# A change to a kernel

A Trainium2 kernel in Tile. Each change is traced through the code before it is run; then its result is given, and at the end why.

## The inputs

From the reference program:

~~~python
D_MODEL = 1024
BATCH = 1
SEQ = 2048
DEPTH = 1
GRID_W = 64
CTX_LEN = 256
N_HEADS = 8
N_KV_HEADS = 2
HEAD_DIM = 64
KV_GROUP = N_HEADS // N_KV_HEADS
ATTN_WIDTH = N_HEADS * HEAD_DIM
KV_WIDTH = N_KV_HEADS * HEAD_DIM
WINDOW = 128
BLOCK = 128
ROPE_THETA = 10000.0
POOL_WINDOWS = (2, 4, 8, 16)
N_POOL_GROUPS = 4
POOL_WIDTH = D_MODEL - ATTN_WIDTH
POOL_GROUP_DIM = POOL_WIDTH // N_POOL_GROUPS
MIX_WIDTH = ATTN_WIDTH + POOL_WIDTH
IN_COLS = ATTN_WIDTH + 2 * KV_WIDTH + POOL_WIDTH
N_EXPERTS = 64
TOP_K = 8
N_EXPERT_GROUPS = 8
EXPERTS_PER_GROUP = N_EXPERTS // N_EXPERT_GROUPS
TOPK_GROUPS = 4
D_EXPERT = 256
D_SHARED = 256
ROUTED_SCALE = 2.5
EXPERT_BLOCK = 128
EPS = 1e-6
kernel_name = "hybrid_window_gqa_pool_moe_dit_layer"
F32 = jnp.float32
_drawn_inputs = setup_inputs
def setup_inputs(seed: int = 0) -> dict:
    key = jax.random.key(seed)
    ks = jax.random.split(key, 24)
    D, L = D_MODEL, DEPTH
    def nrm(k, shape, scale):
        return jax.random.normal(k, shape, F32) * scale
    return {
        "x": nrm(ks[0], (BATCH, SEQ, D), 1.0),
        "c": nrm(ks[1], (BATCH, D), 1.0),
        "ctx": nrm(ks[2], (BATCH, CTX_LEN, D), 1.0),
        "c_ctx": nrm(ks[3], (D,), 1.0),
        "w_ada": nrm(ks[4], (L, D, 6 * D), 0.5 * D ** -0.5),
        "b_ada": nrm(ks[5], (L, 6 * D), 0.02),
        "norm1_g": 1.0 + nrm(ks[6], (L, D), 0.05),
        "norm2_g": 1.0 + nrm(ks[7], (L, D), 0.05),
        "w_in": nrm(ks[8], (L, D, IN_COLS), D ** -0.5),
        "attn_sink": nrm(ks[9], (L, N_HEADS), 0.5),
        "pool_w": nrm(ks[10], (L, N_POOL_GROUPS, POOL_GROUP_DIM, POOL_GROUP_DIM), POOL_GROUP_DIM ** -0.5),
        "pool_scale": 1.0 + nrm(ks[11], (L, POOL_WIDTH), 0.1),
        "w_out": nrm(ks[12], (L, MIX_WIDTH, D), MIX_WIDTH ** -0.5),
        "w_router": nrm(ks[13], (L, D, N_EXPERTS), D ** -0.5),
        "router_bias": nrm(ks[14], (L, N_EXPERTS), 0.01),
        "w_gate": nrm(ks[15], (L, N_EXPERTS, D, D_EXPERT), D ** -0.5),
        "w_up": nrm(ks[16], (L, N_EXPERTS, D, D_EXPERT), D ** -0.5),
        "w_down": nrm(ks[17], (L, N_EXPERTS, D_EXPERT, D), D_EXPERT ** -0.5),
        "ws_gate": nrm(ks[18], (L, D, D_SHARED), D ** -0.5),
        "ws_up": nrm(ks[19], (L, D, D_SHARED), D ** -0.5),
        "ws_down": nrm(ks[20], (L, D_SHARED, D), D_SHARED ** -0.5),
        "final_g": 1.0 + nrm(ks[21], (D,), 0.05),
    }
def setup_inputs(seed=0):
    import zlib
    import numpy as np
    out = dict(_drawn_inputs(seed))
    spreads = {}
    factors = {'attn_sink': 8.0}
    for name, (base, spread) in spreads.items():
        noise = np.random.default_rng([zlib.crc32(name.encode()), seed]).standard_normal(out[name].shape)
        drawn = base * np.exp(spread * noise) if base else spread * noise
        out[name] = __import__('jax').numpy.asarray(drawn.astype(out[name].dtype))
    for name, factor in factors.items():
        out[name] = (out[name] * factor).astype(out[name].dtype)
    return out
~~~

## The kernel

This version passes the check below. Parts that the changes do not touch are left out, as marked.

~~~python
import functools
from contextlib import ExitStack
import numpy as np
import concourse.bass as bass
import concourse.tile as tile
from concourse import mybir
from concourse._compat import with_exitstack
F32 = mybir.dt.float32
F32R = mybir.dt.float32r
BF = mybir.dt.bfloat16
I32 = mybir.dt.int32
AF = mybir.ActivationFunctionType
# ... lines 13 to 16 left out
P = 128
D = 1024
# ... lines 19 to 36 left out
RAWS = 6
# ... lines 38 to 58 left out
    before = np.broadcast_to((g[None, :] < g[:, None]).astype(f).reshape(1, 64), (P, 64))
# ... lines 60 to 78 left out
def layer(ctx: ExitStack, tc, a, rope, cpack, out, stop=99):
    nc = tc.nc
    V, G, A, T, SY = nc.vector, nc.gpsimd, nc.scalar, nc.tensor, nc.sync
    x = a["x"][0]
    dp = ctx.enter_context(tc.tile_pool(name="dscr", bufs=1, space=DRAM))
# ... lines 84 to 93 left out
    const = ctx.enter_context(tc.tile_pool(name="const", bufs=1))
# ... lines 95 to 111 left out
    def init_tables(pool):
        zero = pool.tile([P, D], F32, name="raw")
# ... lines 114 to 120 left out
    def split(hi, lo, src, E=V):
        return (A.activation(hi, src, AF.Copy),
                E.tensor_tensor(lo, src, hi.bitcast(F32), op=OP.subtract))
    def mm3(ps, lh, ll, rh, rl, first=True, last=True):
        T.matmul(ps, lh, rh, start=first, stop=False)
        T.matmul(ps, lh, rl, start=False, stop=False)
        T.matmul(ps, ll, rh, start=False, stop=last)
    def rstd_of(pool, ssq, tag=""):
# ... lines 129 to 138 left out
        for _ in range(3):
# ... lines 140 to 150 left out
    def wait_for(later, earlier):
        tc.add_manual_dep(later.ins, earlier.ins.name, mybir.DependencyInfo(
            mybir.DependencyClass.Sync, mybir.DependencyReason.DATA), reason="room on the queues")
    def by_chunk(ap):
        return ap.rearrange("p (q c) -> p c q", c=8)
    def norm_mod(pool, small, xt, am, bm, name, E=G, store=None, bufs=1, chunked=False):
# ... lines 157 to 159 left out
        if store is not None:
# ... lines 161 to 169 left out
    with ExitStack() as ph:
        wp = ph.enter_context(tc.tile_pool(name="p_w", bufs=1))
        hp = ph.enter_context(tc.tile_pool(name="p_h", bufs=1))
        qp = ph.enter_context(tc.tile_pool(name="p_pool", bufs=1))
        sp = ph.enter_context(tc.tile_pool(name="p_s", bufs=1))
        small = ph.enter_context(tc.tile_pool(name="p_small", bufs=2))
        pq = ph.enter_context(tc.tile_pool(name="p_q", bufs=2, space=PSUM))
        pt = ph.enter_context(tc.tile_pool(name="p_t", bufs=3, space=PSUM))
        pm = ph.enter_context(tc.tile_pool(name="p_m", bufs=1, space=PSUM))
# ... lines 179 to 182 left out
        A.activation(cs, craw, AF.Exp, scale=-1.0)
# ... lines 184 to 191 left out
        def load_x(src):
            xt = hp.tile([P, D], F32, name="xt", bufs=2)
            SY.dma_start(xt, src)
            return xt
        def token_tile(xt, am_, bm_, E=G):
            h = norm_mod(hp, small, xt, am_, bm_, "h", E)
            hh, hl = [], []
            for u in range(2):
# ... lines 200 to 202 left out
                hi = hp.tile([P, 4, P], F32R, name="hh", bufs=4)
                lo = sp.tile([P, 4, P], F32R, name="hl", bufs=4)
                split(hi, lo, ps)
                hh += [hi[:, k] for k in range(4)]
                hl += [lo[:, k] for k in range(4)]
            return hh, hl
        def store_kv(ps_k, ps_v, t0, rp):
# ... lines 210 to 214 left out
            for r in range(2):
                if rp is None:
# ... lines 217 to 225 left out
        with tc.tile_pool(name="p_early", bufs=1, side="right") as ep:
# ... lines 227 to 237 left out
            for m, n in enumerate((2, 3, 0, 1)):
# ... lines 239 to 241 left out
                for j0 in range(0, 8, 2):
                    wa = ep.tile([P, 2, 512], F32, name="wa", bufs=6)
                    SY.dma_start(wa, wada[:, j0:j0 + 2, sl])
                    hi, lo = wih[:, j0:j0 + 2, c0:c0 + 512], wil[:, j0:j0 + 2, c0:c0 + 512]
                    split(hi, lo, wa, G if j0 == 2 else V)
                    for j in range(2):
                        jj = j0 + j
                        T.matmul(ps[:4, :512], cs4[:, :, jj], hi[:, j], start=(jj == 0), stop=False)
                        T.matmul(ps[:4, :512], cs4[:, :, jj], lo[:, j], start=False, stop=(jj == 7))
# ... lines 251 to 256 left out
                half = slice((n % 2) * 512, (n % 2) * 512 + 512)
                for r in range(2):
                    pb = pt.tile([P, 512], F32, name="tr")
                    T.matmul(pb, both[:, r:r + 1].to_broadcast([4, P]), mr, start=True, stop=True)
                    if n >= 2:
                        V.scalar_tensor_tensor((am, amc)[r][:, half], pb, 1.0, ng[:, half], op0=OP.add, op1=OP.mult)
                    else:
                        A.activation((bm, bmc)[r][:, half], pb, AF.Copy)
# ... lines 265 to 280 left out
        with tc.tile_pool(name="p_late", bufs=1, reuse_waits="tile", side="right") as lp:
# ... lines 282 to 322 left out
            def wout_prep(k):
                raw = lp.tile([P, D], F32, name="raw")
                SY.dma_start(raw, a["w_out"][0, k * P:(k + 1) * P, :])
                if k < 4:
                    G.tensor_tensor(raw, raw, g1, op=OP.mult)
                else:
                    for n in range(2):
                        ps = pm.tile([P, 512], F32, name="pp")
                        T.matmul(ps, pwT[:, k - 4, :], raw[:, n * 512:(n + 1) * 512], start=True, stop=True)
                        V.tensor_tensor(raw[:, n * 512:(n + 1) * 512], ps, g1[:, n * 512:(n + 1) * 512],
                                        op=OP.mult)
                hi = lp.tile([P, D], F32R, name="whi")
                lo = lp.tile([P, D], F32R, name="wlo")
                split(hi, lo, raw)
                SY.dma_start(WOd[:, 0, k], hi.bitcast(F32))
                SY.dma_start(WOd[:, 1, k], lo.bitcast(F32))
            def fold_prep():
                pw = lp.tile([P, 4, P], F32, name="raw")
# ... lines 341 to 353 left out
            def pool_sums(ch):
                E = V if ch == 8 else G
                lo, hi, src, o = chunk(ch)
                ln = src.shape[2]
                pw[ch] = qp.tile([P, 4, 280], F32, name="pw", bufs=1)
                for g in range(4):
                    cur = src[:, g, :]
# ... lines 361 to 372 left out
                    assert a0 <= o and a1 >= o + hi - lo
            def pool_diff(ch):
                lo, hi, src, o = chunk(ch)
                n = hi - lo
                sm = pw.pop(ch)
                for h in range(2):
# ... lines 379 to 381 left out
                    for g in range(2):
                        V.scalar_tensor_tensor(d[:, g, :n], sm[:, 2 * h + g, o:o + n], 1.0 / WINDOWS[2 * h + g],
                                               src[:, 2 * h + g, o:o + n], op0=OP.mult, op1=OP.subtract)
                    for edge, c0, p0 in ((0, 0, 0), (8, 8, n - 8)):
                        if ch == edge:
                            ic = cst[:, C_EDGE:C_EDGE + 64].rearrange("p (g c) -> p g c", g=4)[:, gs, c0:c0 + 8]
                            V.tensor_tensor(d[:, :, p0:p0 + 8], sm[:, gs, o + p0:o + p0 + 8], ic, op=OP.mult)
                            V.tensor_tensor(d[:, :, p0:p0 + 8], d[:, :, p0:p0 + 8],
                                            src[:, gs, o + p0:o + p0 + 8], op=OP.subtract)
                    split(do[:, 0, :, :n], do[:, 1, :, :n], d[:, :, :n])
                    SY.dma_start(Dd[:, :, gs, lo:hi], do[:, :, :, :n].bitcast(F32))
# ... lines 393 to 463 left out
    def route(i, h2, idt, hT, wr, rb, small, pst, psm, tag):
# ... lines 465 to 474 left out
        A.activation(sc, pl[:, :NE], AF.Exp, scale=-1.0)
# ... lines 476 to 508 left out
    def dispatch(i, sel, gt, cum, small, psm, tag):
# ... lines 510 to 529 left out
        si = small.tile([P, 8], I32, name="si")
        V.tensor_scalar(si, s8, -1.0, None, op0=OP.add)
# ... lines 532 to 536 left out
        for k in range(8):
            st = G.indirect_dma_start(out=TAB, in_=pay[:, k, :], in_offset=None,
                                      out_offset=bass.IndirectOffsetOnAxis(ap=si[:, k:k + 1], axis=0))
# ... lines 540 to 542 left out
    with ExitStack() as ph:
        ep = ph.enter_context(tc.tile_pool(name="a_e", bufs=1, reuse_waits="tile", side="right"))
        vp_ = ph.enter_context(tc.tile_pool(name="a_vw", bufs=1, reuse_waits="tile", side="right"))
        es_ = ph.enter_context(tc.tile_pool(name="a_es", bufs=1, reuse_waits="tile", side="right"))
        ev = ph.enter_context(tc.tile_pool(name="a_ev", bufs=1, reuse_waits="tile", side="right"))
        np_ = ph.enter_context(tc.tile_pool(name="a_nm", bufs=2, reuse_waits="tile"))
        tp_ = ph.enter_context(tc.tile_pool(name="a_th", bufs=1, reuse_waits="tile"))
        wps = [ph.enter_context(tc.tile_pool(name="a_w%d" % n, bufs=1, reuse_waits="tile")) for n in range(2)]
        vp = ph.enter_context(tc.tile_pool(name="a_v", bufs=1, reuse_waits="tile"))
        lp = ph.enter_context(tc.tile_pool(name="a_l", bufs=1, reuse_waits="tile"))
        small = ph.enter_context(tc.tile_pool(name="a_small", bufs=2, reuse_waits="tile"))
        pss = ph.enter_context(tc.tile_pool(name="a_ss", bufs=2, space=PSUM, reuse_waits="tile"))
        pst = ph.enter_context(tc.tile_pool(name="a_t", bufs=2, space=PSUM, reuse_waits="tile"))
        psm = ph.enter_context(tc.tile_pool(name="a_m", bufs=2, space=PSUM, reuse_waits="tile"))
# ... lines 557 to 590 left out
        live = {}
# ... lines 592 to 596 left out
        def scores(i, kv):
# ... lines 598 to 604 left out
            for j in range(4):
# ... lines 606 to 612 left out
                V.tensor_tensor_reduce(pj[:, :nk], ss[:, CTX:CTX + nk], mk, scale=-HD ** -0.5,
                                       scalar=nsink[:, h:h + 1], op0=OP.add, op1=OP.min,
                                       accum_out=nm[:, j:j + 1])
                A.activation(pj[:, :nk], pj[:, :nk], AF.Exp, bias=nm[:, j:j + 1], scale=-1.0,
                             accum_out=den[:, j:j + 1])
                pr.append(pj)
# ... lines 619 to 623 left out
            for j in range(4):
                A.activation(pr[j][:, :nk], pr[j][:, :nk], AF.Copy, scale=den[:, j:j + 1])
            live[i][kv] = pr
        def values(i, kv):
            vw, nl = live[i]["v"], live[i]["qk"][2]
            if kv == 0:
                live[i]["at"] = (vp.tile([P, 4, P], F32R, name="ath", bufs=2),
                                 vp.tile([P, 4, P], F32R, name="atl", bufs=2))
# ... lines 632 to 645 left out
            lo = tp_.tile([64, 4, P], F32, name="pvl", bufs=2)
            A.activation(lo, pv[64:128], AF.Copy)
            af = tp_.tile([P, 2, P], F32, name="af", bufs=2)
            for r in range(2):
                V.tensor_tensor(af[64 * r:64 * r + 64], pv[0:64, r::2, :], lo[:, r::2, :], op=OP.add)
# ... lines 651 to 657 left out
                lh, ll = (dw[:, 0, k], dw[:, 1, k]) if k < 4 else (ath[:, k - 4], atl[:, k - 4])
                kk = (k + 4) % 8
                mm3(po, lh, ll, wo[n][0][:, kk], wo[n][1][:, kk], k == 0, k == 7)
            tail["add"] = V.tensor_tensor(xt[:, sl], po, xt[:, sl], op=OP.add)
            if n == 1:
                late = i >= NT - 2
                h2 = norm_mod(lp, small, xt, am, bm, *(("xt", V) if i == NT - 1 else ("h2", V if late else G)),
                              (A if late else SY, ACC[i * P:(i + 1) * P, :]), 2 if i == NT - 1 else 1, True)
                (G if late else SY).dma_start(X2[i * P:(i + 1) * P, :], h2)
                live[i]["h2"] = h2
        def routed(i):
            hT = tp_.tile([P, 8, P], F32, name="hT")
            h2 = live.pop(i)["h2"]
            return route(i, h2, ident, hT, wr, rb, small, pst, psm, "mm")
        scores(0, 0)
        for u in (1, 0):
            for n in range(2):
                for m in range(2):
                    wo_in = G.dma_start(wo[n][m][:, 4 * u:4 * u + 4],
                                        WOd[:, m, 4 * u:4 * u + 4, n * 512:n * 512 + 512])
                    wait_for(wo_in, tail["q"])
        SY.dma_start(wr, a["w_router"][0].rearrange("(p k) e -> p k e", p=P))
        SY.dma_start(rb, bcast(a["router_bias"]))
        scores(0, 1)
        for i in range(NT + 1):
            if i + 2 < NT:
                with tc.issue_after(wo_in.ins) if i == 0 else ExitStack():
                    load_qk(i + 2)
            if i + 1 < NT:
                load_v(i + 1)
            if i < NT:
                load_dx(i)
            if i < NT:
                for u in range(2):
                    values(i, u)
                    if i:
                        project(i - 1, u)
                    if i + 1 < NT:
                        scores(i + 1, u)
                    if i >= 2:
                        if u == 0:
                            sg_ = routed(i - 2)
                        else:
                            cum = dispatch(i - 2, *sg_, cum, small, psm, "mm")
            else:
                project(NT - 1, 0)
                project(NT - 1, 1)
        cumc = const.tile([P, NE], BF, name="cumc")
        V.tensor_copy(cumc, cum)
    if stop <= 2:
        return scr
    wgu = (a["w_gate"][0], a["w_up"][0])
    with ExitStack() as ph:
        rawp = ExitStack()
        rp_ = rawp.enter_context(tc.tile_pool(name="m_raw", bufs=1, reuse_waits="tile", side="right"))
        wp = ph.enter_context(tc.tile_pool(name="m_w", bufs=1, reuse_waits="tile"))
        xp = ph.enter_context(tc.tile_pool(name="m_x", bufs=1, reuse_waits="tile"))
        wp2 = ph.enter_context(tc.tile_pool(name="m_w2", bufs=1, reuse_waits="tile"))
        yp = ph.enter_context(tc.tile_pool(name="m_y", bufs=1, reuse_waits="tile"))
        gp = ph.enter_context(tc.tile_pool(name="m_g", bufs=1, reuse_waits="tile"))
        small = ph.enter_context(tc.tile_pool(name="m_small", bufs=3, reuse_waits="tile"))
        psg = ph.enter_context(tc.tile_pool(name="m_pg", bufs=3, space=PSUM, reuse_waits="tile"))
# ... lines 720 to 765 stand in the diff
        def fetch(rows, load):
            xs = []
            for b in range(0, rows, P):
                r = min(P, rows - b)
                xg = gp.tile([P, D], F32R, name="xg", bufs=5)
                xs.append((xg, b, r, load(xg.bitcast(F32), b, r)))
            return xs
        lastx = []
        def transpose_x(xs):
            rows = sum(r for _, _, r, _ in xs)
            parts = []
            for name in ("xh", "xl"):
                if rows <= 256:
                    t = xp.tile([P, 8, 256], F32R, name=name, bufs=3)
                    parts.append([t[:, :4], t[:, 4:]])
                else:
                    parts.append([xp.tile([P, 4, 512], F32R, name=name, bufs=3) for _ in range(2)])
            xh, xl = parts
            def step(xg, b, r, done, u):
                tp = xg.bitcast(F32).rearrange("p (k t) -> p k t", k=8)[:, 4 * u:4 * u + 4, :]
                if not done:
                    tr = pst.tile([P, 4, P], F32R, name="tr")
                    for k in range(4):
                        T.transpose(tr[:, k, :r], xg[:r, (4 * u + k) * P:(4 * u + k + 1) * P], identr[:r, :r])
                    tp = tr.bitcast(F32)[:, :, :r]
                lastx[:] = [split(xh[u][:, :, b:b + r], xl[u][:, :, b:b + r], tp)[1]]
            return (xh, xl), [functools.partial(step, *x, u) for x in xs for u in range(2)]
        def ffn1(rows, xh, xl, gu, steps=()):
            steps = list(steps)
            each = -(-len(steps) // 4)
            def some():
                for _ in range(min(each, len(steps))):
                    steps.pop(0)()
            hh = [yp.tile([P, 512], F32R, name="fhh", bufs=4) for _ in range(2)]
            hl = [yp.tile([P, 512], F32R, name="fhl", bufs=4) for _ in range(2)]
            if rows >= 256:
                sgs = []
                for u in range(2):
                    for f in range(2):
                        ps_ = psg.tile([P, 512], F32, name="g")
                        fs = slice(f * P, (f + 1) * P)
                        for k in range(8):
                            w = gu[u][k // 4]
                            mm3(ps_[:, :rows], w[:, 0, k % 4, fs], w[:, 1, k % 4, fs],
                                xh[k // 4][:, k % 4, :rows], xl[k // 4][:, k % 4, :rows], k == 0, k == 7)
                        some()
                        if u == 0:
                            sg = yp.tile([P, 512], F32, name="sg", bufs=2)
                            A.activation(sg[:, :rows], ps_[:, :rows], AF.Silu)
                            sgs.append(sg)
                        else:
                            V.tensor_tensor(sgs[f][:, :rows], ps_[:, :rows], sgs[f][:, :rows], op=OP.mult)
                            split(hh[f][:, :rows], hl[f][:, :rows], sgs[f][:, :rows])
            else:
                for b in range(0, rows, P):
                    r = min(P, rows - b)
                    pg = psg.tile([P, 2, DE], F32, name="g")
                    for u in range(2):
                        for k in range(8):
                            w = gu[u][k // 4]
                            mm3(pg[:r, u], xh[k // 4][:, k % 4, b:b + r], xl[k // 4][:, k % 4, b:b + r],
                                w[:, 0, k % 4], w[:, 1, k % 4], k == 0, k == 7)
                    sg = yp.tile([P, 512], F32, name="sg", bufs=2)
                    sv = sg[:r, :DE]
                    A.activation(sv, pg[:r, 0], AF.Silu)
                    V.tensor_tensor(sv, pg[:r, 1], sv, op=OP.mult)
                    tp = pst.tile([P, 4, P], F32, name="tr")
                    for f in range(2):
                        T.transpose(tp[:, f, :r], sg[:r, f * P:(f + 1) * P], ident[:r, :r])
                    for f in range(2):
                        split(hh[f][:, b:b + r], hl[f][:, b:b + r], tp[:, f, :r])
            while steps:
                some()
            return hh, hl
        def ffn2(rows, hh, hl, wd, put):
            for b in range(0, rows, P):
                r = min(P, rows - b)
                y = [None]
                for n in range(2):
                    py = psy.tile([P, 512], F32, name="y")
                    for f in range(2):
                        mm3(py[:r], hh[f][:, b:b + r], hl[f][:, b:b + r], wd[f][0][:, n * 512:(n + 1) * 512],
                            wd[f][1][:, n * 512:(n + 1) * 512], f == 0, f == 1)
                    put(b, r, n, py, y)
        def units(rows):
            if rows <= 512:
                return [(0, rows)]
            w = 256 if rows <= 640 else 384
            return [(0, w), (w, rows - w)]
        TV = TAB.rearrange("(e p b) t -> e p (b t)", e=NE, p=P)
        def gather(xg, idx):
            G.indirect_dma_start(out=xg, out_offset=None, in_=X2,
                                 in_offset=bass.IndirectOffsetOnAxis(ap=idx, axis=0))
        def scatter(y, idx):
            G.indirect_dma_start(out=ACC, out_offset=bass.IndirectOffsetOnAxis(ap=idx, axis=0),
                                 in_=y, in_offset=None, compute_op=OP.add)
# ... lines 862 to 868 stand in the diff
                return True
            return load
        def run(work, between, at):
            flat = []
            for si, (raw, us) in enumerate(work):
# ... lines 874 to 883 stand in the diff
            xt[0], steps = transpose_x(xs.pop(0))
            for step in steps:
                step()
            between(0)
            between(1)
            for n, (si, ui, nu, rows, load, put) in enumerate(flat):
                at(n, len(flat))
                flush = at(n + 1, len(flat), True)
                if flush:
                    behind()
                steps = []
                if n and n + 1 < len(flat):
                    xt[n + 1], steps = transpose_x(xs.pop(n + 1))
# ... lines 897 to 905 stand in the diff
                if n + 2 < len(flat):
# ... lines 907 to 917 stand in the diff
                    behind = lambda: None
            behind()
        def shared_put(o):
            def put(b, r, n, py, y):
                if n == 0:
                    y[0] = yp.tile([P, D], F32, name="yo", bufs=2)
                A.activation(y[0][:, n * 512:(n + 1) * 512], py, AF.Copy)
                if n == 1:
                    scatter(y[0], tok[:, (o + b) // P:(o + b) // P + 1])
            return put
        eo_k = const.tile([1, NE], I32, name="eok")
        nov = const.tile([1, 1], I32, name="nov")
        ovt = const.tile([1, 2, 192], I32, name="ovt")
        THR = dp.tile([P, 192], F32, name="THR")
        def sort_experts(sp, cum):
            ec = sp.tile([NE, 68 + 192], F32, name="ec")
            SY.dma_start(ec, cpack[:NE, C_ECOL:C_ECOL + 260])
            item = ec[:, 68:]
            pc = psy.tile([P, 512], F32, name="y")
            T.matmul(pc[:NE, :NE], onesb[:, :NE], cum, start=True, stop=True)
            pc2 = psy.tile([P, 512], F32, name="y")
            T.matmul(pc2[:NE, 0:1], cum, onesb[:, 0:1], start=True, stop=True)
            cv = sp.tile([NE, 2], F32, name="cv")
            V.tensor_copy(cv[:, 0:1], pc2[:NE, 0:1])
            V.tensor_copy(cv[:, 1:2], ec[:, 64:65])
            eq = sp.tile([NE, NE], F32, name="meq")
            V.scalar_tensor_tensor(eq, pc[:NE, :NE], cv[:, 0:1], ec[:, :NE], op0=OP.is_equal, op1=OP.mult)
            rank = sp.tile([NE, 1], F32, name="rank")
            oh = sp.tile([NE, NE], F32, name="oh")
            V.scalar_tensor_tensor(oh, pc[:NE, :NE], cv[:, 0:1], eq, op0=OP.is_gt, op1=OP.add, accum_out=rank)
            V.tensor_scalar(oh, item[:, :NE], rank, None, op0=OP.is_equal)
            po = psy.tile([P, 512], F32, name="y")
            T.matmul(po[:1, :NE], ec[:, 64:65], oh, start=True, stop=True)
            eo = sp.tile([1, NE], I32, name="eo")
            V.tensor_copy(eo, po[:1, :NE])
            ps = psy.tile([P, 512], F32, name="y")
            T.matmul(ps[:NE, 0:2], oh, cv, start=True, stop=True)
            cj = sp.tile([NE, 2], F32, name="cj")
            V.tensor_copy(cj, ps[:NE, 0:2])
            nb = sp.tile([NE, 1], I32, name="nb")
            V.tensor_scalar(nb, cj[:, 0:1], 127.0, None, op0=OP.add)
            V.tensor_scalar(nb, nb, 7, None, op0=OP.logical_shift_right)
            nv = sp.tile([NE, 1], F32, name="nv")
            V.tensor_tensor(nv, nb, ec[:, 66:67], op=OP.subtract)
            ov = sp.tile([NE, 1], F32, name="ov")
            V.scalar_tensor_tensor(ov, cj[:, 0:1], ec[:, 65:66], nv, op0=OP.is_gt, op1=OP.mult)
            ovb = sp.tile([NE, 1], BF, name="ovb")
            V.tensor_copy(ovb, ov)
            pv = psy.tile([P, 512], F32, name="y")
            T.matmul(pv[:NE, 0:1], tri[:NE, :NE], ovb, start=True, stop=True)
            T.matmul(pv[:NE, 1:2], onesb[:NE, :NE], ovb, start=True, stop=True)
            st = sp.tile([NE, 2], F32, name="st")
            V.tensor_copy(st, pv[:NE, 0:2])
            V.tensor_copy(nov, st[0:1, 1:2])
            en = sp.tile([NE, 1], F32, name="en")
            V.tensor_tensor(en, st[:, 0:1], ov, op=OP.add)
            aw = sp.tile([NE, 192], F32, name="aw")
            V.tensor_scalar(aw, item, st[:, 0:1], None, op0=OP.is_ge)
            V.scalar_tensor_tensor(aw, item, en, aw, op0=OP.is_lt, op1=OP.mult)
            vals = sp.tile([NE, 2], F32, name="vals")
            V.tensor_tensor(vals[:, 0:1], ec[:, 66:67], st[:, 0:1], op=OP.subtract)
            V.scalar_tensor_tensor(vals[:, 1:2], vals[:, 0:1], -float(P), ec[:, 65:66], op0=OP.mult, op1=OP.add)
# ... lines 980 to 984 left out
            V.tensor_tensor(ovt[:, 1, :], pb[:1, 0:192], item[0:1], op=OP.add)
            thw = sp.tile([NE, P], F32, name="thw")
            V.tensor_copy(thw, vals[:, 1:2].to_broadcast([NE, P]))
            pth = psy.tile([P, 512], F32, name="y")
            T.matmul(pth[:, 0:192], thw, aw, start=True, stop=True)
            itb = sp.tile([P, 192], F32, name="itb")
            SY.dma_start(itb, cpack[:, C_ITEM:C_ITEM + 192])
            V.scalar_tensor_tensor(itb, itb, -float(P), pth[:, 0:192], op0=OP.mult, op1=OP.add)
            SY.dma_start(THR, itb)
            V.tensor_copy(eo_k, eo)
        rt = ExitStack()
        late = {}
        def between(part):
            if part == 0:
                rp = rt.enter_context(tc.tile_pool(name="m_route", bufs=1, reuse_waits="tile"))
                wr = yp.tile([P, 8, NE], F32, name="fhh", bufs=4)
                SY.dma_start(wr, a["w_router"][0].rearrange("(p k) e -> p k e", p=P))
                rb = rp.tile([P, NE], F32, name="rb")
                SY.dma_start(rb, bcast(a["router_bias"]))
                late["r"] = rp, wr, rb
                late["cum"] = cumc
            if part == 2:
                with tc.tile_pool(name="m_sort", bufs=1, reuse_waits="tile") as sp:
                    sort_experts(sp, late["cum"])
                return
            rp, wr, rb = late["r"]
            i = NT - 2 + part
            h2 = gp.tile([P, D], F32R, name="xg", bufs=5)
            SY.dma_start(h2.bitcast(F32), X2[i * P:(i + 1) * P, :])
            hT = yp.tile([P, D], F32, name="yo", bufs=2).rearrange("p (k t) -> p k t", k=8)
            sel = route(i, h2, identr, hT, wr, rb, rp, pst, psy, "y")
            late["cum"] = dispatch(i, *sel, late["cum"], rp, psy, "y")
            if part == 1:
                cumf = const.tile([P, NE], BF, name="cumc2")
                V.tensor_copy(cumf, late["cum"])
                late["cum"] = cumf
                rt.close()
        def expert_of(j):
            with tc.issue_after(last[0].ins) if last else ExitStack():
                return SY.value_load(eo_k[0:1, j:j + 1], min_val=0, max_val=NE - 1)
        tabs = {}
        def table(n):
            if n < len(order):
                nb = -(-CAPS[order[n]] // P)
                tabs[n] = small.tile([P, 5, 2], F32, name="tb", bufs=8)
                last[:] = [SY.dma_start(tabs[n][:, :nb], TV[bass.ds(expert_of(order[n]), 1)]
                                        .rearrange("o p b -> p (o b)")[:, :2 * nb])]
        def slot(n, j):
            def raw():
                if n == 0:
                    for m in range(3):
                        table(m)
                e = expert_of(j)
                r = raw_weights(wgu[0][bass.ds(e, 1)].rearrange("o (p c) f -> p (o c) f", p=P),
                                wgu[1][bass.ds(e, 1)].rearrange("o (p c) f -> p (o c) f", p=P),
                                a["w_down"][0][bass.ds(e, 1)].rearrange("o (c p) f -> p (o c) f", p=P))
                table(n + 3)
                return r
            us = []
            for o, w in units(CAPS[j]):
                def load(xg, b, r, o=o, n_=n):
                    gather(xg[:r], tabs[n_][:r, (o + b) // P, 0:1].bitcast(I32))
                def put(b, r, n, py, y, o=o, n_=n):
# ... lines 1048 to 1054 stand in the diff
                        scatter(y[0][:r], tabs[n_][:r, q, 0:1].bitcast(I32))
                us.append((w, load, put))
            return raw, us
        order = []
        for j in range(NE // 2):
            order += [j, NE - 1 - j]
        def overflow(sp):
            n_ov = nc.values_load(nov[0:1, 0:1], min_val=0, max_val=192)
            with tc.For_i(0, n_ov, 1) as it:
                e = SY.value_load(ovt[0:1, 0, bass.ds(it, 1)], min_val=0, max_val=NE - 1)
                q = SY.value_load(ovt[0:1, 1, bass.ds(it, 1)], min_val=0, max_val=15)
                tb = sp.tile([P, 2], F32, name="otb")
                SY.dma_start(tb, TV[bass.ds(e, 1)].rearrange("o p (b t) -> p (o b) t", t=2)[:, bass.ds(q, 1), :]
                             .rearrange("p b t -> p (b t)"))
                th = sp.tile([P, 1], F32, name="oth")
                SY.dma_start(th, THR[:, bass.ds(it, 1)])
                pid = sp.tile([P, 2], F32, name="opid")
                G.iota(pid[:, 0:1], pattern=[[0, 1]], base=0, channel_multiplier=1,
                       allow_small_or_imprecise_dtypes=True)
                V.tensor_scalar(pid[:, 1:2], pid[:, 0:1], th, None, op0=OP.is_ge)
                rows = sp.tile([P, 2], F32, name="orow")
                V.tensor_copy(rows[:, 0:1], tb[:, 0:1].bitcast(I32))
                V.tensor_scalar(rows[:, 0:1], rows[:, 0:1], float(S), None, op0=OP.subtract)
                V.tensor_tensor(rows[:, 0:1], rows[:, 0:1], pid[:, 0:1], op=OP.subtract)
                V.tensor_scalar(pid[:, 0:1], pid[:, 0:1], float(S), None, op0=OP.add)
                V.scalar_tensor_tensor(rows[:, 0:1], rows[:, 0:1], pid[:, 1:2], pid[:, 0:1],
                                       op0=OP.mult, op1=OP.add)
                idx = sp.tile([P, 1], I32, name="oidx")
                V.tensor_copy(idx, rows[:, 0:1])
                V.tensor_tensor(rows[:, 1:2], tb[:, 1:2], pid[:, 1:2], op=OP.mult)
                xg = sp.tile([P, D], F32, name="oxg")
                gather(xg, idx[:, 0:1])
                xT = sp.tile([P, 8, P], F32, name="oxT")
                for u in range(2):
                    tp = pst.tile([P, 4, P], F32, name="tr")
                    for k in range(4):
                        T.transpose(tp[:, k, :], xg[:, (4 * u + k) * P:(4 * u + k + 1) * P], ident)
                    A.activation(xT[:, 4 * u:4 * u + 4, :], tp, AF.Copy)
                pg = psg.tile([P, 512], F32, name="g")
                for u in range(2):
                    wg = sp.tile([P, 8, DE], F32, name="owg")
                    SY.dma_start(wg, wgu[u][bass.ds(e, 1)].rearrange("o (p c) f -> p (o c) f", p=P))
                    for k in range(8):
                        T.matmul(pg[:, u * DE:(u + 1) * DE], xT[:, k, :], wg[:, k, :], start=(k == 0),
                                 stop=(k == 7))
                wd = sp.tile([P, 2, D], F32, name="owg")
                SY.dma_start(wd, a["w_down"][0][bass.ds(e, 1)].rearrange("o (c p) f -> p (o c) f", p=P))
                sg = sp.tile([P, DE], F32, name="osg")
                A.activation(sg, pg[:, :DE], AF.Silu)
                V.tensor_tensor(sg, pg[:, DE:], sg, op=OP.mult)
                tp = pst.tile([P, 4, P], F32, name="tr")
                for f in range(2):
                    T.transpose(tp[:, f, :], sg[:, f * P:(f + 1) * P], ident)
                hT_ = sp.tile([P, 2, P], F32, name="ohT")
                V.tensor_copy(hT_, tp[:, :2])
                yo = sp.tile([P, D], F32, name="oyo")
                for n in range(2):
                    py = psy.tile([P, 512], F32, name="y")
                    for f in range(2):
                        T.matmul(py, hT_[:, f, :], wd[:, f, n * 512:(n + 1) * 512],
                                 start=(f == 0), stop=(f == 1))
                    V.scalar_tensor_tensor(yo[:, n * 512:(n + 1) * 512], py, rows[:, 1:2],
                                           g2[:, n * 512:(n + 1) * 512], op0=OP.mult, op1=OP.mult)
                scatter(yo, idx[:, 0:1])
        fin = {}
        def final_load(t, ac=None):
            if ac is None:
                ac = fin["p"].tile([P, D], F32, name="ac", bufs=4)
            SY.dma_start(ac, ACC[t * P:(t + 1) * P, :])
            return ac
        def final_norm(t0, acs):
            n = len(acs)
            ssq = small.tile([P, 2], F32, name="ssq2", bufs=2)
            for k, ac in enumerate(acs):
                sq = fin["p"].tile([P, D], F32, name="sq")
                A.activation(sq, ac, AF.Square, accum_out=ssq[:, k:k + 1])
            r = rstd_of(small, ssq[:, :n], "2" if n == 2 else "")
            for k, ac in enumerate(acs):
                V.scalar_tensor_tensor(ac, ac, r[:, k:k + 1], fin["g"], op0=OP.mult, op1=OP.mult)
                SY.dma_start(out[0, (t0 + k) * P:(t0 + k + 1) * P, :], ac)
        def early_put(b, r, n, py, y):
            if b == 0 and n == 0:
                fin["y"] = wp.tile([P, 2, D], F32, name="gu", bufs=6)
            A.activation(fin["y"][:, b // P, n * 512:(n + 1) * 512], py, AF.Copy)
        def final_put(o):
            def put(b, r, n, py, y):
                t = (o + b) // P
                sl = slice(n * 512, (n + 1) * 512)
                V.tensor_tensor(fin[t][:, sl], py, fin[t][:, sl], op=OP.add)
                if n == 1 and t >= NT - 2:
                    final_norm(t, [fin.pop(t)])
                elif n == 1 and t % 2 == 1:
                    final_norm(t - 1, [fin.pop(t - 1), fin.pop(t)])
                if n == 1 and t == NT - 5:
                    acs = [final_load(4 * SH0 + k) for k in range(2)]
                    for k, ac in enumerate(acs):
                        V.tensor_tensor(ac, ac, fin["y"][:, k], op=OP.add)
                    final_norm(4 * SH0, acs)
            return put
        def at(n, total, ask=False):
            u = n - (total - len(fins))
            if ask:
                return u >= 1
            if u == 1:
                rawp.close()
                with tc.tile_pool(name="o_s", bufs=1, side="right") as sp:
                    overflow(sp)
                fin["p"] = ph.enter_context(tc.tile_pool(name="f_s", bufs=1, reuse_waits="tile", side="right"))
                fin["g"] = fin["p"].tile([P, D], F32, name="fg")
                SY.dma_start(fin["g"], bcast(a["final_g"].rearrange("(o d) -> o d", o=1)))
                for t in range(0, 4 * SH0, 2):
# ... lines 1166 to 1172 stand in the diff
                            fin[NT - 6 + k] = final_load(NT - 6 + k, ac)
        fins = [(256, 1024, early_put), (512, 1280, final_put(1280)), (256, 1792, final_put(1792))]
        work = [(shared_raw, [(512, shared_unit(512 * q), shared_put(512 * q)) for q in range(SH0)])]
        work += [slot(n, j) for n, j in enumerate(order)]
        work += [(shared_raw, [(w, shared_unit(o), put) for w, o, put in fins])]
        run(work, between, at)
    return scr
_INS = ["x", "c", "ctx", "c_ctx", "w_ada", "b_ada", "norm1_g", "norm2_g", "w_in", "attn_sink", "pool_w",
        "pool_scale", "w_out", "w_router", "router_bias", "w_gate", "w_up", "w_down", "ws_gate", "ws_up",
        "ws_down", "final_g"]
def kernel(**inputs):
    import concourse.bacc as _bacc
    from concourse.bass_utils import run_bass_kernel_spmd as _run
    nc = _bacc.Bacc("TRN2", target_bir_lowering=False, num_devices=1)
    arrays, aps = {}, {}
    rope, cpack = shape_constants()
    named = [(n, np.ascontiguousarray(inputs[n])) for n in _INS] + [("rope", rope), ("cpack", cpack)]
    for name, arr in named:
        arrays[f"in_{name}_dram"] = arr
        aps[name] = nc.dram_tensor(f"in_{name}_dram", arr.shape, mybir.dt.from_np(arr.dtype),
                                   kind="ExternalInput").ap()
    out = nc.dram_tensor("out_0_dram", (1, S, D), F32, kind="ExternalOutput").ap()
    with tile.TileContext(nc) as tc:
        layer(tc, aps, aps["rope"], aps["cpack"], out)
    r = _run(nc, [arrays], core_ids=[0])
    return r.results[0]["out_0_dram"]
~~~

## The check

Each version is built for the chip and then run in the instruction-level simulator with its race detector on. The run must end, and the outputs must be finite and agree with the reference within bounds. A version can fail by a data race, a semaphore race, a deadlock, NaN or inf, wrong values, a read of memory that it has not written, or a refusal by the build. The simulator fills memory that was never written with NaN and refuses most reads of bytes that still belong to an earlier tile. Tile gives a tile its slot at its first write; tiles of one tag take their slots in the order in which the code first writes them, while other ready work may be reordered; a deadlock over slots is found when the kernel is built.

## Change 1, to the kernel above

~~~diff
--- before.py
+++ after.py
@@ -720,46 +720,50 @@
         pst = ph.enter_context(tc.tile_pool(name="m_pt", bufs=2, space=PSUM, reuse_waits="tile"))
         psy = ph.enter_context(tc.tile_pool(name="m_py", bufs=3, space=PSUM, reuse_waits="tile"))
         last = []
-        pieces, more_raw = [], []
+        downs, more_room = [], []
         g2 = small.tile([P, D], F32, name="g2", bufs=1)
         identr = small.tile([P, P], F32R, name="identr", bufs=1)
         V.tensor_copy(identr, ident)
         def raw_weights(g_src, u_src, d_src):
-            def piece():
-                pieces.append(1)
-                if len(pieces) % (RAWS + 1) == 0:
-                    if len(pieces) == RAWS + 1:
-                        more_raw.append(rawp.enter_context(tc.tile_pool(name="m_rawx", bufs=1, reuse_waits="tile",
-                                                                        side="right")))
-                    return more_raw[0].tile([P, D], F32, name="rawx", bufs=1)
-                return rp_.tile([P, D], F32, name="raw", bufs=RAWS)
             raws = []
             for src in (g_src, u_src):
                 for half in range(2):
-                    r = piece().rearrange("p (c f) -> p c f", c=4)
-                    SY.dma_start(r, src[:, 4 * half:4 * half + 4, :])
+                    r = rp_.tile([P, D], F32, name="raw", bufs=RAWS).rearrange("p (c f) -> p c f", c=4)
+                    last[:] = [SY.dma_start(r, src[:, 4 * half:4 * half + 4, :])]
                     raws.append(r)
-            for f in range(2):
-                r = piece()
-                last[:] = [SY.dma_start(r, d_src[:, f, :])]
-                raws.append(r)
-            return raws
+            def down():
+                ds = []
+                for f in range(2):
+                    r = rp_.tile([P, D], F32, name="rawd", bufs=2)
+                    last[:] = [SY.dma_start(r, d_src[:, f, :])]
+                    ds.append(r)
+                return ds
+            return raws, down
+        def out_tile(n):
+            if n is not None:
+                downs.append(n)
+                if len(downs) % 3 == 0:
+                    if not more_room:
+                        more_room.append(rawp.enter_context(tc.tile_pool(name="m_yox", bufs=1, reuse_waits="tile",
+                                                                         side="right")))
+                    return more_room[0].tile([P, D], F32, name="yox", bufs=1)
+            return yp.tile([P, D], F32, name="yo", bufs=2)
         def split_weights(raws, ins=None):
             gu = []
-            for r in raws[:4]:
+            for r in raws:
                 w = wp.tile([P, 2, 4, DE], F32R, name="gu", bufs=6)
                 two = split(w[:, 0], w[:, 1], r)
                 if ins is not None:
                     ins.append(two)
                 gu.append(w)
             return [gu[:2], gu[2:]]
-        def split_down(raws):
+        def split_down(raws, scaled):
             wd = []
-            for r in raws[4:6]:
-                if len(raws) > 6:
+            for r in raws:
+                if scaled:
                     V.tensor_tensor(r, r, g2, op=OP.mult)
-                hi = wp2.tile([P, D], F32R, name="wdh", bufs=3)
-                lo = wp2.tile([P, D], F32R, name="wdl", bufs=3)
+                hi = wp2.tile([P, D], F32R, name="wdh", bufs=2)
+                lo = wp2.tile([P, D], F32R, name="wdl", bufs=2)
                 split(hi, lo, r)
                 wd.append((hi, lo))
             return wd
@@ -862,7 +866,7 @@
         def shared_raw():
             return raw_weights(a["ws_gate"][0].rearrange("(p c) f -> p c f", p=P),
                                a["ws_up"][0].rearrange("(p c) f -> p c f", p=P),
-                               a["ws_down"][0].rearrange("(c p) f -> p c f", p=P)) + ["scale"]
+                               a["ws_down"][0].rearrange("(c p) f -> p c f", p=P))
         def shared_unit(o):
             def load(xg, b, r):
                 SY.dma_start(xg, XT[(o + b) // P])
@@ -874,10 +878,16 @@
                 for ui, u in enumerate(us):
                     flat.append((si, ui, len(us)) + u)
             firsts = []
-            raws = {0: work[0][0]()}
+            raws, downs_in = {}, {}
+            def load_weights(s):
+                raws[s], downs_in[s] = work[s][0]()
+            def down_of(s):
+                return split_down(downs_in.pop(s), s in (0, len(work) - 1))
+            load_weights(0)
+            downs_in[0] = downs_in[0]()
             xs = {0: fetch(*flat[0][3:5]), 1: fetch(*flat[1][3:5])}
             SY.dma_start(g2, bcast(MODS[0:1, 5 * D:6 * D]))
-            gus = {0: split_weights(raws[0], firsts)}
+            gus = {0: split_weights(raws.pop(0), firsts)}
             queue_after(tail["square"], firsts[1][0])
             queue_after(tail["add"], firsts[1][1])
             xt = {}
@@ -897,9 +907,10 @@
                 h = ffn1(rows, *xt.pop(n), gus[si], steps)
                 if n == 0:
                     with tc.issue_after(lastx[0].ins):
-                        wds = {0: split_down(raws.pop(0))}
+                        wds = {0: down_of(0)}
                     between(2)
-                    raws[1] = work[1][0]()
+                    load_weights(1)
+                    downs_in[1] = downs_in[1]()
                     xt[1], steps = transpose_x(xs.pop(1))
                     for step in steps:
                         step()
@@ -907,11 +918,15 @@
                     xs[n + 2] = fetch(*flat[n + 2][3:5])
                 if n and not flush:
                     behind()
-                if ui == 0 and si + 1 < len(work):
-                    gus[si + 1] = split_weights(raws[si + 1])
-                    wds[si + 1] = split_down(raws.pop(si + 1))
-                    if si + 2 < len(work):
-                        raws[si + 2] = work[si + 2][0]()
+                if ui == 0:
+                    if si:
+                        wds[si] = down_of(si)
+                        if si + 1 < len(work):
+                            downs_in[si + 1] = downs_in[si + 1]()
+                    if si + 1 < len(work):
+                        gus[si + 1] = split_weights(raws.pop(si + 1))
+                        if si + 2 < len(work):
+                            load_weights(si + 2)
                 behind = functools.partial(ffn2, rows, *h, wds[si], put)
                 if flush:
                     behind()
@@ -1048,7 +1063,7 @@
                     q = (o + b) // P
                     gate = tabs[n_][:r, q, 1:2]
                     if n == 0:
-                        y[0] = yp.tile([P, D], F32, name="yo", bufs=2)
+                        y[0] = out_tile(n_)
                     sl = slice(n * 512, (n + 1) * 512)
                     V.scalar_tensor_tensor(y[0][:r, sl], py[:r], gate, g2[:r, sl], op0=OP.mult, op1=OP.mult)
                     if n == 1:
@@ -1166,7 +1181,7 @@
                     final_norm(t, [final_load(t), final_load(t + 1)])
                     if t == 2:
                         room = [yp.tile([P, D], F32, name="yo", bufs=2) for _ in range(2)]
-                        room += [wp2.tile([P, D], F32, name=t, bufs=3) for t in ("wdh", "wdl")]
+                        room += [wp2.tile([P, D], F32, name=t, bufs=2) for t in ("wdh", "wdl")]
                         more = wp.tile([P, 2, D], F32, name="gu", bufs=6)
                         room += [more[:, 0], more[:, 1]]
                         for k, ac in enumerate(room):
~~~

### Trace

**Step 1. The hunks, in order.**
- `raw_weights`: gate and up pieces go to tag `raw` (6 slots). Down pieces go to a new tag `rawd` (2 slots) and are loaded by a returned `down`. Pool `m_rawx` goes.
- `out_tile`: every third expert output goes to a new one-slot tag `yox` in pool `m_yox`.
- `split_weights` takes four pieces. `split_down` takes a `scaled` flag, and `wdh`/`wdl` go from 3 slots to 2.
- `shared_raw` drops the `"scale"` marker.
- `run`: new dicts and helpers. The down split of work `si` moves to `si`'s own turn.
- Expert `put` calls `out_tile(n_)`.
- `at`: the `room` tiles on tags `wdh`/`wdl` carry `bufs=2`.

**Step 2. Space.** One [P, D] F32 tile is 4 KiB per partition. Before: raw 24, rawx 4, wdh+wdl 24, in all 52 KiB. After: raw 24, rawd 8, yox 4, wdh+wdl 16, again 52 KiB. Before the extra pool opens, both versions hold 48 KiB, so `m_route` and `m_sort` have the same room. `m_yox` opens at the third expert output, after `between(2)` has closed `m_sort`. No growth.

**Step 3. Is every dict entry present when it is read?** Start: `load_weights(0)` gives four pieces and `down`, and `downs_in[0] = downs_in[0]()` loads two. At n=0, `down_of(0)` pops them with scaled true, then `load_weights(1)` and `downs_in[1]()` run. The `ui == 0` block skips the `if si` part, splits `raws.pop(1)` and calls `load_weights(2)`.

At the first unit of si=1, `down_of(1)` finds a list, `downs_in[2]()` replaces the function by a list, `raws.pop(2)` is split, and `load_weights(3)` runs. A middle turn repeats this. At the last work item, 65, `down_of(65)` finds the list made on turn 64, with scaled true because 65 is `len(work) - 1`; the three fins units all use it. The names close.

**Step 4. Do two `rawd` slots and six `raw` slots suffice?** `downs_in[si + 1]()` comes just after `down_of(si)`, whose splits are the last readers of the former pair. `raw` rotates 0-3, then 4,5,0,1, then 2,3,4,5. `load_weights(si + 2)` follows `split_weights(raws.pop(si + 1))`, so each slot's former reader stands earlier in the code. The second `gu` pair of the next item waits for `ffn1` of the present item. That `ffn1` needs only `xh`/`xl` and its own `gu`, neither of which waits on weight loads.

**Step 5. Does the delayed down load use a stale expert index?** `d_src` is built with `e = expert_of(j)`, and `down` issues a turn later, after `table(n + 3)` has made another `value_load`. Each call returns its own value, and nothing printed writes over an old one. The value merely lives longer. How registers are assigned is not printed, and no line here shows a clash.

**Step 6. Do two slots of `wdh`/`wdl` carry ordinary turns?** On si's first unit, `behind()` emits the previous item's last `ffn2` before `wds[si] = down_of(si)`. Both slots' readers are thus earlier in the code. For a two-unit expert, unit 1's turn emits unit 0's `ffn2`, and the next item's turn emits unit 1's before its split. On the flush turn, `behind()` runs even before `ffn1`. No cycle arises here.

**Step 7. `out_tile`.** Outputs go yo, yo, yox, and so on. Each is written by VectorE in both halves, then read by `scatter`. The counter advances once per `b`, at inner n=0, and the tile is kept in `y[0]`, so n=1 writes and scatters the same one. Shape [P, D] and `[:r]` slices match. `rawp.close()` also ends `m_yox`; all expert puts are emitted by then, since the turn before flushed. Closed by `if flush: behind()`.

**Step 8. Who holds `wdh` when `room` asks for it?** `fins` has three units: 256 rows at 1024, 512 at 1280, 256 at 1792. The second starts at row 1280, so t runs 10 to 13; the third gives t = 14, 15. With S=2048, NT=16. The `early_put` unit at 1024 covers t=8, 9, so `4 * SH0` is 8 and the loop does reach t=2.

The unit with n = total-3 is the fins item's first. On that turn `wds[65] = down_of(65)` writes two `wdh` and two `wdl` tiles. Both slots of each tag are now occupied.

At n = total-2, `at` has u = 1 and builds
`room += [wp2.tile([P, D], F32, name=t, bufs=2) for t in ("wdh", "wdl")]`.
The order is room[0], room[1] = yo; room[2] = wdh; room[3] = wdl; room[4], room[5] = halves of a `gu` tile. Then `fin[NT - 6 + k] = final_load(NT - 6 + k, ac)`, so fin[12] is the `wdh` tile and fin[13] the `wdl` tile. Their first write is the load from ACC.

With three slots the third was free once item 64 had finished. With two, the load of fin[12] must wait for the last reader of one of `wd[0][0]` and `wd[1][0]`.

**Step 9. Can those readers finish first?** In `ffn2` each half runs `for f in range(2)` over `wd[f][0]` and `wd[f][1]`, so both hi tiles and both lo tiles are read for every `b`: for t = 10 to 13 and again for t = 14 and 15. A slot becomes free only after t=15's matmuls.

PSUM tag `y` has 3 slots. For t=12, n=0, `mm3` fills `py`, and its release needs
`V.tensor_tensor(fin[t][:, sl], py, fin[t][:, sl], op=OP.add)`
with t=12, which reads fin[12]. So t=12 n=0, t=12 n=1 and t=13 n=0 fill the three slots. The `py` of t=13 n=1 has none until one of the three is added to its `fin` tile, fin[12] or fin[13].

The cycle is: load of fin[12] → slot of `wdh` → matmuls of t=13 to 15 → slot of `y` → add of t=12 → load of fin[12]. Reordering ready work cannot break it: tiles of one tag are first written in code order, and no member is ever ready. fin[13] on `wdl` is caught likewise.

**Step 10. Other members of `room`.** The two `yo` tiles wait on finished scatters. The `gu` tile has a slot: four for item 65, one for `fin["y"]`, a sixth for `more`. Only the two cut tags fail.

**Step 11. Weighing.** The dictionaries, space, raw slots and output rotation hold. The cut from 3 to 2 slots removes the spare that the final accumulator loads borrow while the shared down weights are still in use. The cycle is present on every schedule and should be found when slots are assigned in the build, before any simulated value exists. Forecast: a deadlock over slots.

Verdict before the run: it deadlocks (chance of passing: 4 in 100).

### Result

The version deadlocked.

~~~text
DeadlockException: Deadlock detected!
Tile wdh_28376 (needed by I-28381, InstDMACopy from kernel.py::1138) is waiting for a slot of tag 'wdh' (without tag= or offset=, a tile's tag is its name) of pool 'm_w2' (bufs=2); all of that tag's slots are held by wdh_28139, wdh_28144.
Tile wdl_28377 (needed by I-28382, InstDMACopy from kernel.py::1138) is waiting for a slot of tag 'wdl' (without tag= or offset=, a tile's tag is its name) of pool 'm_w2' (bufs=2); all of that tag's slots are held by wdl_28140, wdl_28145.
Tile y_28687 (needed by I-28688, InstMatmult from kernel.py::125) is waiting for a slot of tag 'y' (without tag= or offset=, a tile's tag is its name) of pool 'm_py' (bufs=3); all of that tag's slots are held by y_28663, y_28671, y_28679.
If the tiles on a line above must be live at the same time, raise bufs= for their tag or give some of them another tag.
  line 1210, in kernel: with tile.TileContext(nc) as tc:
~~~

## Trying a fix

Steps 8 and 9 found this: wdh_28376 and wdl_28377 are the `room` tiles for fin[12] and fin[13], behind the shared weights' two slots each; y_28687 finds `m_py`'s three slots held. A repair can give both loads slots of their own, free of the shared down weights.

~~~diff
--- before.py
+++ after.py
@@ -1182,5 +1182,5 @@
                     if t == 2:
                         room = [yp.tile([P, D], F32, name="yo", bufs=2) for _ in range(2)]
-                        room += [wp2.tile([P, D], F32, name=t, bufs=2) for t in ("wdh", "wdl")]
+                        room += [fin["p"].tile([P, D], F32, name="acx", bufs=2) for _ in range(2)]
                         more = wp.tile([P, 2, D], F32, name="gu", bufs=6)
                         room += [more[:, 0], more[:, 1]]
~~~

The loads of fin[12] and fin[13] then wait on earlier users of that space and no longer on the shared down weights, so the adds can release `y`. Pool `f_s` grows from 24 to 32 KiB; `rawp.close()` returns 36 KiB (`raw` 24, `rawd` 8, `yox` 4), so it fits. The remaining risk is a fault that the build never reached: registers held longer for the late down loads, or a race reported by the simulator. Neither shows in printed lines. Chance of passing: 86 in 100.

The patched version passed the check.

The run confirms the repair in the simulator; the patched version was not run on a chip. The patch cures the fault: fin[12] and fin[13] no longer need a slot that the shared down weights hold. The two loads still wait for the earlier writes to `ACC` as well, which do not depend on them. The patch keeps the change, drops the kernel's older borrowing of `wdh` and `wdl` in `room`, and gives up 8 KiB more in `f_s`. The pass also answers the forecast's doubts about registers and races, for the check.

## Why change 1 failed

The deciding rule, from the code and the message, is that a tile keeps its slot until its last use, here its last reader, so when every slot of the tag is held, a new tile waits for every use of one of the old tiles, even uses that depend on the new tile. Before the change, the third slot of each tag protected these lines: item 65 left it unused.

On a chip. The build stops while the instructions are being ordered, so no program exists and nothing reaches a chip.

The trace in hindsight. The trace's forecast was right; steps 8 and 9 decided it.

One step is false. Step 4 says of `xh`/`xl` and `gu`, "neither of which waits on weight loads". `split_weights` fills `gu` from the `raw` tiles, which `SY.dma_start(r, src[:, 4 * half:4 * half + 4, :])` loads, so `gu` does wait. Those loads belong to an earlier turn, so no cycle follows.

The open doubt in step 5, registers for the longer-lived expert index, is settled for the simulator by the patched version, which keeps the delayed `down`. SH0 stands in left-out lines; step 8 inferred it from the units.

To carry over. When a tag's `bufs` is lowered, find every other place that takes a tile of that tag, here `room` in `at`, and ask whether the old holders can finish without the new tile. Follow the chain through other slots whose release needs that tile, here the PSUM slots of `y`.
